# A change to a kernel

A Trainium2 kernel in Tile for eight cores. Each change is traced through the code before it is run; then its result is given, and at the end why.

## The inputs

From the reference program:

~~~python
D_MODEL = 1024
BATCH = 1
SEQ = 256
DEPTH = 1
HEAD_DIM = 64
N_DIFF_HEADS = D_MODEL // HEAD_DIM // 2
DIFF_QK_DIM = HEAD_DIM // 2
N_DIL_HEADS = D_MODEL // HEAD_DIM // 2
N_HEADS_TOTAL = N_DIFF_HEADS + N_DIL_HEADS
MIX_WIDTH = N_HEADS_TOTAL * HEAD_DIM
DIL_PATTERNS = ((128, 1), (512, 4), (2048, 16))
Q_BLOCK = 128
N_EXPERTS = 32
TOP_K = 4
D_FF = D_MODEL
SWIGLU_LIMIT = 7.0
SWIGLU_ALPHA = 1.702
MOE_BLOCK = 256
NORM_EPS = 1e-5
DIFF_Q_COLS = N_DIFF_HEADS * 2 * DIFF_QK_DIM
DIFF_K_COLS = N_DIFF_HEADS * 2 * DIFF_QK_DIM
DIFF_V_COLS = N_DIFF_HEADS * HEAD_DIM
DIL_Q_COLS = N_DIL_HEADS * HEAD_DIM
DIL_K_COLS = N_DIL_HEADS * HEAD_DIM
DIL_V_COLS = N_DIL_HEADS * HEAD_DIM
IN_COLS = DIFF_Q_COLS + DIFF_K_COLS + DIFF_V_COLS + DIL_Q_COLS + DIL_K_COLS + DIL_V_COLS
kernel_name = "hybrid_diffattn_dilated_moe_block"
_drawn_inputs = setup_float32
def setup_float32(seed: int = 0) -> dict:
    key = jax.random.key(0)
    ks = jax.random.split(key, 18)
    f32 = jnp.float32
    nrm = lambda k, shape, scale: jax.random.normal(k, shape, f32) * scale
    return {
        "x": nrm(ks[0], (BATCH, SEQ, D_MODEL), 1.0),
        "attn_norm_w": 1.0 + nrm(ks[1], (DEPTH, D_MODEL), 0.02),
        "w_in": nrm(ks[2], (DEPTH, D_MODEL, IN_COLS), D_MODEL ** -0.5),
        "diff_lambda_q1": nrm(ks[3], (DEPTH, DIFF_QK_DIM), 0.1),
        "diff_lambda_k1": nrm(ks[4], (DEPTH, DIFF_QK_DIM), 0.1),
        "diff_lambda_q2": nrm(ks[5], (DEPTH, DIFF_QK_DIM), 0.1),
        "diff_lambda_k2": nrm(ks[6], (DEPTH, DIFF_QK_DIM), 0.1),
        "diff_subln_w": 1.0 + nrm(ks[7], (DEPTH, HEAD_DIM), 0.02),
        "w_out": nrm(ks[8], (DEPTH, MIX_WIDTH, D_MODEL), MIX_WIDTH ** -0.5),
        "ffn_norm_w": 1.0 + nrm(ks[9], (DEPTH, D_MODEL), 0.02),
        "router_w": nrm(ks[10], (DEPTH, D_MODEL, N_EXPERTS), D_MODEL ** -0.5),
        "router_b": nrm(ks[11], (DEPTH, N_EXPERTS), 0.01),
        "w_gate_up": nrm(ks[12], (DEPTH, N_EXPERTS, D_MODEL, 2 * D_FF), D_MODEL ** -0.5),
        "b_gate_up": nrm(ks[13], (DEPTH, N_EXPERTS, 2 * D_FF), 0.01),
        "w_down": nrm(ks[14], (DEPTH, N_EXPERTS, D_FF, D_MODEL), D_FF ** -0.5),
        "b_down": nrm(ks[15], (DEPTH, N_EXPERTS, D_MODEL), 0.01),
        "final_norm_w": 1.0 + nrm(ks[16], (D_MODEL,), 0.02),
    }
def setup_float32(seed=0):
    import zlib
    import numpy as np
    out = dict(_drawn_inputs(seed))
    spreads = {}
    factors = {'b_gate_up': 8.0, 'b_down': 8.0, 'final_norm_w': 2.858}
    for name, (base, spread) in spreads.items():
        noise = np.random.default_rng([zlib.crc32(name.encode()), seed]).standard_normal(out[name].shape)
        drawn = base * np.exp(spread * noise) if base else spread * noise
        out[name] = __import__('jax').numpy.asarray(drawn.astype(out[name].dtype))
    for name, factor in factors.items():
        out[name] = (out[name] * factor).astype(out[name].dtype)
    return out
def setup_inputs():
    return {k: jnp.asarray(v).astype(jnp.bfloat16) for k, v in setup_float32(0).items()}
~~~

## The kernel

This version passes the check below. Lines that stand in the diff are not repeated here, as marked.

~~~python
import math
import ml_dtypes
import numpy as np
import concourse.bass as bass
import concourse.tile as tile
# ... lines 6 to 11 stand in the diff
SYNC_DEP = mybir.DependencyInfo(mybir.DependencyClass.Sync, mybir.DependencyReason.DATA)
CORES = ("core_a", "core_b", "hbm")
D = 1024
# ... lines 15 to 20 stand in the diff
NEG = -1e30
LAM_INIT = 0.8 - 0.6 * math.exp(0.0)
def input_shard_spec():
    return {
        "w_out": (None, None, CORES),
        "router_w": (None, CORES, None),
        "w_gate_up": (None, CORES, None, None),
        "b_gate_up": (None, CORES, None),
        "w_down": (None, CORES, None, None),
        "b_down": (None, CORES, None),
# ... lines 31 to 255 stand in the diff
            po = PA.tile([128, 256], F32, name="po", tag="ps")
# ... lines 257 to 265 stand in the diff
            nc.vector.tensor_scalar(rwf[:], rw[:], vecT[:, 17:18], None, ALU.mult)
            for i in range(2):
# ... lines 268 to 284 stand in the diff
        lg = M.tile([128, 66], F32, name="lg")
# ... lines 286 to 294 stand in the diff
        ex = M.tile([128, 2, 32], F32, name="ex")
        ge = M.tile([128, 2, 32], F32, name="ge")
        gs = M.tile([128, 2], F32, name="gs")
        rgs = M.tile([128, 2], F32, name="rgs")
        for i in range(2):
            nc.vector.scalar_tensor_tensor(logit[:, i, :], lg3[:, i, 0:32], r2[:, i:i + 1], rb[:], ALU.mult, ALU.add)
            nc.vector.max(out=m8[:, i, :], in_=logit[:, i, :])
        nc.vector.tensor_scalar(negm[:], m8[:, :, 0], -1.0, None, ALU.mult)
        for i in range(2):
            nc.scalar.activation(ex[:, i, :], logit[:, i, :], ACT.Exp, bias=negm[:, i:i + 1])
        for i in range(2):
            nc.vector.scalar_tensor_tensor(ge[:, i, :], logit[:, i, :], m8[:, i, 3:4], ex[:, i, :], ALU.is_ge, ALU.mult, accum_out=gs[:, i:i + 1])
# ... lines 307 to 317 stand in the diff
        sel = M.tile([128, 8, SLOTS], BF16, name="sel")
        selr = M.tile([128, 2, 4 * SLOTS], BF16, name="selr")
        nc.vector.tensor_tensor(sel[:], iota.unsqueeze(1).to_broadcast([128, 8, SLOTS]),
                                posm[:].rearrange("p i j -> p (i j)").unsqueeze(2).to_broadcast([128, 8, SLOTS]), ALU.is_equal)
        for i in range(2):
            nc.vector.tensor_scalar(selr[:, i, :], sel[:, 4 * i:4 * i + 4, :].rearrange("p j s -> p (j s)"), r2[:, i:i + 1], None, ALU.mult)
        xg = M.tile([128, 8, 4 * SLOTS], BF16, name="xg")
        for k in range(8):
            pg = PM.tile([128, 4 * SLOTS], F32, name=f"pg{k}", tag="ps")
            for i in range(2):
                nc.tensor.matmul(pg[:], lhsT=x2all[:, k, i, :], rhs=selr[:, i, :], start=(i == 0), stop=(i == 1))
            if k % 2 == 0:
                nc.vector.tensor_scalar(xg[:, k, :], pg[:], vecT[:, 8 + k:9 + k], None, ALU.mult)
            else:
                nc.scalar.activation(xg[:, k, :], pg[:], ACT.Copy, scale=vecT[:, 8 + k:9 + k])
        gg = M.tile([128, 2, 4], F32, name="gg")
        nc.vector.tensor_mul(gg[:], gl[:], rgs[:].unsqueeze(2).to_broadcast([128, 2, 4]))
        selg = M.tile([128, 8, SLOTS], BF16, name="selg")
        nc.vector.tensor_mul(selg[:], sel[:], gg[:].rearrange("p i j -> p (i j)").unsqueeze(2).to_broadcast([128, 8, SLOTS]))
# ... lines 337 to 359 stand in the diff
            act = M.tile([128, 8, SLOTS], BF16, name=f"act{j}", tag="act")
            fl = lambda t: t[:].rearrange("p f s -> p (f s)")
            nc.vector.tensor_scalar(g[:], fl(pgu[0]), LIMIT, None, ALU.min)
            nc.scalar.activation(sg[:], g[:], ACT.Sigmoid, scale=ALPHA)
            nc.vector.tensor_scalar(u[:], fl(pgu[1]), LIMIT, -LIMIT, ALU.min, ALU.max)
            nc.vector.scalar_tensor_tensor(u[:], u[:], 1.0, g[:], ALU.add, ALU.mult)
# ... lines 366 to 409 stand in the diff
~~~

## The check

Each version is built for the chip and then run in the instruction-level simulator with its race detector on. The run must end, and the outputs must be finite and agree with the reference within bounds. A version can fail by a data race, a semaphore race, a deadlock, NaN or inf, wrong values, a read of memory that it has not written, or a refusal by the build. The simulator fills memory that was never written with NaN and refuses most reads of bytes that still belong to an earlier tile. Tile gives a tile its slot at its first write; tiles of one tag take their slots in the order in which the code first writes them, while other ready work may be reordered; a deadlock over slots is found when the kernel is built.

## Change 1, to the kernel above

~~~diff
--- before.py
+++ after.py
@@ -6,6 +6,7 @@
 from concourse import mybir
 F32 = mybir.dt.float32
 BF16 = mybir.dt.bfloat16
+F16 = mybir.dt.float16
 ACT = mybir.ActivationFunctionType
 ALU = mybir.AluOpType
 AX = mybir.AxisListType
@@ -15,6 +16,7 @@
 T = 256
 NE_LOC = 4
 SLOTS = 64
+NBUF = 15
 EPS = 1e-5
 LIMIT = 7.0
 ALPHA = 1.702
@@ -31,225 +33,206 @@
     }
 def _tables():
     q = np.arange(128)[:, None]
-    dist, causal, lnm = [], [], []
+    slopes = 2.0 ** (-8.0 * np.arange(1, 17) / 16)
+    bias = np.zeros((8, 128, 768 + SLOTS), np.float32)
     for i in range(2):
-        k = np.arange(128 * (i + 1))[None, :]
-        d = (q + 128 * i) - k
+        n, o = 128 * (i + 1), 128 * i
+        d = (q + 128 * i) - np.arange(n)[None, :]
         ok = d >= 0
         m = (ok & (d <= 128)).astype(np.float64) + (ok & (d % 4 == 0)) + (ok & (d % 16 == 0))
-        dist.append(-d)
-        causal.append(np.where(ok, 0.0, NEG))
-        lnm.append(np.where(m > 0, np.log(np.maximum(m, 1)), NEG))
-    bf = ml_dtypes.bfloat16
-    cat = lambda xs: np.concatenate(xs, axis=1)
+        lnm = np.where(m > 0, np.log(np.maximum(m, 1)), 0.0)
+        for c in range(8):
+            bias[c, :, o:o + n] = np.where(ok, -slopes[2 * c] * d, NEG)
+            bias[c, :, 384 + o:384 + o + n] = np.where(m > 0, -slopes[2 * c + 1] * d + lnm, NEG)
+    bias[:, :, 768:] = np.arange(SLOTS, dtype=np.float32) - 512.0
     tri = (np.arange(128)[:, None] < np.arange(128)[None, :]).astype(np.float32)
-    blk = (np.arange(128)[:, None] % 32 == np.arange(128)[None, :] % 32).astype(np.float32)
-    iota = np.broadcast_to(np.arange(SLOTS, dtype=np.float32) - 512.0, (128, SLOTS))
-    cb = np.concatenate([cat(dist), cat(causal), tri, np.ones((128, 128))], axis=1).astype(bf)
-    cf = np.concatenate([cat(lnm), blk, iota], axis=1).astype(np.float32)
-    slopes = 2.0 ** (-8.0 * np.arange(1, 17) / 16)
-    sl = np.stack([slopes[0::2], slopes[1::2]], axis=1).astype(np.float32)
-    own = np.zeros((8, 128, 2, 32), np.float32)
-    for c in range(8):
-        for t in range(32):
-            own[c, (32 * c + t) % 128, (32 * c + t) // 128, t] = 1.0
-    return cb, cf, sl, own.reshape(8, 128, 64).astype(bf)
+    cb = np.concatenate([np.eye(128), tri], axis=1).astype(ml_dtypes.bfloat16)
+    return cb, bias
 def kernel(tc, ins, outs):
     nc = tc.nc
     out = outs[0]
-    cb_np, cf_np, sl_np, own_np = _tables()
-    ident_d = nc.inline_tensor(np.eye(128).astype(ml_dtypes.bfloat16), name="c_ident")
+    cb_np, bias_np = _tables()
     cb_d = nc.inline_tensor(cb_np, name="c_bf")
-    cf_d = nc.inline_tensor(cf_np, name="c_f32")
-    sl_d = nc.inline_tensor(sl_np, name="c_slope")
-    own_d = nc.inline_tensor(own_np, name="c_own")
+    bias_d = nc.inline_tensor(bias_np, name="c_bias")
     pid_sp = nc.sync.partition_id()
     pid_pool = nc.gpsimd.partition_id()
     pid_dve = nc.vector.partition_id()
     from contextlib import ExitStack
     with ExitStack() as st:
         P = st.enter_context(tc.sbuf_pool(name="persist", bufs=1))
-        W = st.enter_context(tc.sbuf_pool(name="weights", bufs=14))
-        mixall = P.tile([128, 8, 256], BF16, name="mixall")
+        W = st.enter_context(tc.sbuf_pool(name="weights", bufs=NBUF))
+        mixall = P.tile([128, 8, 256], F16, name="mixall")
         lgall = P.tile([128, 8, 66], F32, name="lgall")
         x2all = P.tile([128, 8, 2, 128], BF16, name="x2all")
         recv = P.tile([128, 8, 256], BF16, name="recv")
-        every = P.tile([128, 8, 256], BF16, name="every")
+        every = P.tile([128, 8, 260], BF16, name="every")
         cc = st.enter_context(tc.collective(
             replica_groups=[list(range(8))],
             shared_outs=[mixall[:], lgall[:], x2all[:], recv[:], every[:]],
             sems=5,
         ))
-        ident = P.tile([128, 128], BF16, name="ident")
-        cb = P.tile([128, 1024], BF16, name="cb")
-        cf = P.tile([128, 576], F32, name="cf")
-        sl = P.tile([128, 2], F32, name="sl")
-        own = P.tile([128, 2, 32], BF16, name="own")
+        cb = P.tile([128, 256], BF16, name="cb")
+        ones = P.tile([128, 128], BF16, name="ones")
+        half = P.tile([128, 2], F32, name="half")
         vec = P.tile([32, 128], BF16, name="vec")
         vecT = P.tile([128, 32], F32, name="vecT")
-        lamv = P.tile([128, 4, 32], BF16, name="lamv")
-        wo = P.tile([128, 8, 128], BF16, name="wo")
-        xs = P.tile([128, 2, 128], BF16, name="xs")
+        bias = P.tile([128, 768 + SLOTS], F32, name="bias")
         rw = P.tile([128, 32], BF16, name="rw")
         rb = P.tile([128, 32], BF16, name="rb")
-        fnw = P.tile([128, 256], BF16, name="fnw")
+        fnw = P.tile([128, 128], BF16, name="fnw")
         bgu = P.tile([128, 2048], BF16, name="bgu")
         bd = P.tile([128, 1024], BF16, name="bd")
-        rx = P.tile([128, 2], F32, name="rx")
-        dist = cb[:, 0:384]
-        causal = cb[:, 384:768]
-        tri = cb[:, 768:896]
-        ones = cb[:, 896:1024]
-        lnm = cf[:, 0:384]
-        blk = cf[:, 384:512]
-        iota = cf[:, 512:576]
+        x2res = P.tile([128, 2, 128], F32, name="x2res")
+        ident = cb[:, 0:128]
+        tri = cb[:, 128:256]
+        iota = bias[:, 768:768 + SLOTS]
+        def rsqrt_mean(dst, tmp, ssum, n):
+            nc.vector.tensor_scalar(tmp, ssum, 1.0 / n, EPS, ALU.mult, ALU.add)
+            nc.gpsimd.tensor_tensor(dst, tmp, half[:, 0:dst.shape[1]], ALU.pow)
         with tc.sbuf_pool(name="phase_a", bufs=1) as A, tc.psum_pool(name="psum_a", bufs=8) as PA:
             x = [A.tile([128, D], BF16, name=f"x{i}") for i in range(2)]
             wi = A.tile([128, 8, 6, 64], BF16, name="wi")
+            wo = A.tile([128, 8, 128], BF16, name="wo")
             xsrc = ins["x"][0].rearrange("(i p) d -> i p d", p=128)
             nc.sync.dma_start(out=x[0][:], in_=xsrc[0])
-            nc.scalar.dma_start(out=ident[:], in_=ident_d[:, :])
             nc.scalar.dma_start(out=x[1][:], in_=xsrc[1])
+            nc.scalar.dma_start(out=cb[:], in_=cb_d[:, :])
             wsrc = ins["w_in"][0].rearrange("(k p) (s e) -> p k s e", p=128, s=6)
-            for n, s in enumerate((0, 3, 1, 4, 2, 5)):
-                nc.sync.dma_start(out=wi[:, :, n, :], in_=wsrc[:, :, s, bass.ds(pid_sp * 64, 64)])
+            wdma = []
+            for n, s in ((2, 1), (3, 4), (0, 0), (1, 3), (4, 2), (5, 5)):
+                wdma.append(nc.sync.dma_start(out=wi[:, :, n, :], in_=wsrc[:, :, s, bass.ds(pid_sp * 64, 64)]))
             nc.gpsimd.memset(vec[:], 1.0)
+            nc.gpsimd.dma_start(out=bias[:], in_=bias_d[bass.ds(pid_pool, 1), :, :].rearrange("o p f -> p (o f)"))
             nc.gpsimd.dma_start(out=vec[0:8, :], in_=ins["attn_norm_w"][0].rearrange("(k p) -> k p", p=128))
             nc.gpsimd.dma_start(out=vec[8:16, :], in_=ins["ffn_norm_w"][0].rearrange("(k p) -> k p", p=128))
             nc.gpsimd.dma_start(out=vec[16:17, 0:64], in_=ins["diff_subln_w"][:, :])
             nc.gpsimd.dma_start(out=vec[17:18, :], in_=ins["ffn_norm_w"][:, bass.ds(pid_pool * 128, 128)])
-            nc.gpsimd.dma_start(out=cb[:], in_=cb_d[:, :])
-            nc.gpsimd.dma_start(out=cf[:], in_=cf_d[:, :])
-            nc.gpsimd.dma_start(out=sl[:], in_=sl_d[bass.ds(pid_pool, 1), :].partition_broadcast(128))
             for n, nm in enumerate(("q1", "k1", "q2", "k2")):
-                nc.gpsimd.dma_start(out=lamv[:, n, :], in_=ins[f"diff_lambda_{nm}"][0].partition_broadcast(128))
+                nc.gpsimd.dma_start(out=vec[18 + n:19 + n, 0:32], in_=ins[f"diff_lambda_{nm}"][:, :])
             nc.gpsimd.dma_start(out=wo[0:64, :, :], in_=ins["w_out"][0, 0:512, :].rearrange("(h r) n -> r h n", h=8))
             nc.gpsimd.dma_start(out=wo[64:128, :, :], in_=ins["w_out"][0, 512:1024, :].rearrange("(h r) n -> r h n", h=8))
-            nc.gpsimd.dma_start(out=xs[:], in_=ins["x"][0].rearrange("(i p) d -> p i d", p=128)[:, :, bass.ds(pid_pool * 128, 128)])
             nc.gpsimd.dma_start(out=rw[:], in_=ins["router_w"][0])
             nc.gpsimd.dma_start(out=rb[:], in_=ins["router_b"][0].partition_broadcast(128))
-            nc.gpsimd.dma_start(out=own[:], in_=own_d[bass.ds(pid_pool, 1), :, :].rearrange("o p f -> p (o f)"))
-            for q in range(4):
-                nc.gpsimd.dma_start(out=fnw[32 * q:32 * q + 32, :], in_=ins["final_norm_w"][256 * q:256 * q + 256].partition_broadcast(32))
-            for j in range(NE_LOC):
-                nc.gpsimd.dma_start(out=bgu[32 * j:32 * j + 1, :], in_=ins["b_gate_up"][0, j:j + 1, :])
-                nc.gpsimd.dma_start(out=bd[32 * j:32 * j + 1, :], in_=ins["b_down"][0, j:j + 1, :])
-            chunks = []
-            dmas = []
-            def load_chunk(src, shape, nm):
-                t = W.tile(shape, BF16, name=nm, tag="w")
-                d = nc.sync.dma_start(out=t[:], in_=src)
-                if len(dmas) >= 2:
-                    tc.add_manual_dep(d.ins, dmas[-2].ins.name, SYNC_DEP, reason="stream pacing")
+            dmas = [wdma[1], wdma[3]]
+            def load_chunk(src, shape, nm, tile_=None):
+                t = tile_ if tile_ is not None else W.tile([128, 4096], BF16, name=nm, tag="w")
+                v = t[:].rearrange("p (k n) -> p k n", k=shape[1])
+                d = nc.sync.dma_start(out=v, in_=src)
+                tc.add_manual_dep(d.ins, dmas[-2].ins.name, SYNC_DEP, reason="stream pacing")
                 dmas.append(d)
-                return t
+                return v
             wg, wd = [], []
             for j in range(NE_LOC):
                 gsrc = ins["w_gate_up"][0, j].rearrange("(c k p) n -> c p k n", p=128, k=2)
                 wg.append([load_chunk(gsrc[c], [128, 2, 2048], f"wg{j}_{c}") for c in range(4)])
-                dsrc = ins["w_down"][0, j].rearrange("(c k p) n -> c p k n", p=128, k=4)
-                wd.append([load_chunk(dsrc[c], [128, 4, 1024], f"wd{j}_{c}") for c in range(2)])
+                dsrc = ins["w_down"][0, j].rearrange("(k p) (h n) -> h p k n", p=128, h=2)
+                wd.append([load_chunk(dsrc[h], [128, 8, 512], f"wd{j}_{h}") for h in range(2)])
+            onesf = A.tile([32, 128], F32, name="onesf")
+            identh = A.tile([128, 128], F16, name="identh")
+            nc.vector.memset(onesf[:], 1.0)
+            nc.vector.memset(ones[:], 1.0)
+            nc.vector.memset(half[:], -0.5)
+            ssq = A.tile([128, 2], F32, name="ssq")
+            mx = A.tile([128, 2], F32, name="mx")
+            rx = A.tile([128, 2], F32, name="rx")
+            sqs = [A.tile([128, D], BF16, name=f"sqs{i}") for i in range(2)]
+            nc.vector.scalar_tensor_tensor(sqs[0][:], x[0][:], 1.0, x[0][:], ALU.mult, ALU.mult, accum_out=ssq[:, 0:1])
+            nc.scalar.activation(sqs[1][:], x[1][:], ACT.Square, accum_out=ssq[:, 1:2])
+            nc.vector.tensor_copy(identh[:], ident)
+            rsqrt_mean(rx[:], mx[:], ssq[:], D)
+            xs = A.tile([128, 2, 128], BF16, name="xs")
+            xn = [A.tile([128, D], F16, name=f"xn{i}") for i in range(2)]
+            xT = A.tile([128, 8, 256], F16, name="xT")
+            for i in range(2):
+                nc.vector.tensor_scalar(xn[i][:], x[i][:], rx[:, i:i + 1], None, ALU.mult)
+                nc.gpsimd.tensor_copy(xs[:, i, :], x[i][:, bass.ds(pid_pool * 128, 128)])
             pv = PA.tile([128, 32], BF16, name="pv", tag="ps")
             nc.tensor.transpose(pv[:], vec[:], ident[0:32, 0:32])
             nc.vector.tensor_copy(vecT[:], pv[:])
-            anw = lambda k: vecT[:, k:k + 1]
-            lam = A.tile([128, 4], F32, name="lam")
-            lscr = A.tile([128, 2, 32], F32, name="lscr")
-            nc.vector.tensor_mul(lscr[:], lamv[:].rearrange("p (a b) f -> p a b f", b=2)[:, :, 0, :], lamv[:].rearrange("p (a b) f -> p a b f", b=2)[:, :, 1, :])
-            nc.vector.tensor_reduce(out=lam[:, 0:2], in_=lscr[:], op=ALU.add, axis=AX.X)
-            nc.scalar.activation(lam[:, 2:4], lam[:, 0:2], ACT.Exp)
+            for i in range(2):
+                px = PA.tile([128, 8, 128], F16, name=f"px{i}", tag="ps")
+                for k in range(8):
+                    nc.tensor.transpose(px[:, k, :], xn[i][:, 128 * k:128 * k + 128], identh[:])
+                nc.vector.tensor_mul(xT[:, 0:5, 128 * i:128 * i + 128], px[:, 0:5, :], vecT[:, 0:5].unsqueeze(2).to_broadcast([128, 5, 128]))
+                for k in range(5, 8):
+                    nc.scalar.activation(xT[:, k, 128 * i:128 * i + 128], px[:, k, :], ACT.Copy, scale=vecT[:, k:k + 1])
+            lam = A.tile([128, 2], F32, name="lam")
+            lprod = A.tile([32, 2], F32, name="lprod")
+            lrow = vecT[0:32, 18:22].rearrange("p (a b) -> p a b", b=2)
+            nc.vector.tensor_mul(lprod[:], lrow[:, :, 0], lrow[:, :, 1])
+            plam = PA.tile([128, 2], F32, name="plam", tag="ps")
+            nc.tensor.matmul(plam[:], lhsT=onesf[:], rhs=lprod[:], start=True, stop=True)
+            nc.scalar.activation(lam[:], plam[:], ACT.Exp)
             neglam = A.tile([128, 1], F32, name="neglam")
-            nc.vector.scalar_tensor_tensor(neglam[:], lam[:, 3:4], -LAM_INIT, lam[:, 2:3], ALU.add, ALU.subtract)
-            bdiff = A.tile([128, 384], F32, name="bdiff")
-            bdil = A.tile([128, 384], F32, name="bdil")
-            nc.vector.scalar_tensor_tensor(bdiff[:], dist, sl[:, 0:1], causal, ALU.mult, ALU.add)
-            nc.vector.scalar_tensor_tensor(bdil[:], dist, sl[:, 1:2], lnm, ALU.mult, ALU.add)
+            nc.vector.scalar_tensor_tensor(neglam[:], lam[:, 1:2], -LAM_INIT, lam[:, 0:1], ALU.add, ALU.subtract)
             colscale = A.tile([128, 1], F32, name="colscale")
             nc.vector.memset(colscale[:], 1.0)
             nc.vector.tensor_scalar(colscale[0:64, :], vecT[0:64, 16:17], 1.0 - LAM_INIT, None, ALU.mult)
-            ssq = A.tile([128, 2], F32, name="ssq")
-            sqs = A.tile([128, D], BF16, name="sqs")
-            for i in range(2):
-                nc.scalar.activation(sqs[:], x[i][:], ACT.Square, accum_out=ssq[:, i:i + 1])
-            lnx = A.tile([128, 2], F32, name="lnx")
-            epst = P.tile([128, 1], F32, name="epst")
-            nc.vector.memset(epst[:], EPS)
-            nc.scalar.activation(lnx[:], ssq[:], ACT.Ln, bias=epst[:], scale=1.0 / D)
-            nc.scalar.activation(rx[:], lnx[:], ACT.Exp, scale=-0.5)
-            sc = A.tile([128, 2, 2], F32, name="sc")
-            nc.vector.tensor_scalar(sc[:, :, 0], rx[:], 32 ** -0.5, None, ALU.mult)
-            nc.vector.tensor_scalar(sc[:, :, 1], rx[:], 0.125, None, ALU.mult)
-            xT = A.tile([128, 8, 256], BF16, name="xT")
-            for i in range(2):
-                px = PA.tile([128, 8, 128], BF16, name=f"px{i}", tag="ps")
-                for k in range(8):
-                    nc.tensor.transpose(px[:, k, :], x[i][:, 128 * k:128 * k + 128], ident[:])
-                nc.vector.tensor_mul(xT[:, :, 128 * i:128 * i + 128], px[:], vecT[:, 0:8].unsqueeze(2).to_broadcast([128, 8, 128]))
             pq = PA.tile([128, 256], F32, name="pq", tag="ps")
             pk = PA.tile([128, 256], F32, name="pk", tag="ps")
+            qT = A.tile([128, 256], F16, name="qT")
+            kT = A.tile([128, 256], F16, name="kT")
             for (dst, s) in ((pk, 2), (pq, 0)):
                 for k in range(8):
                     nc.tensor.matmul(dst[:], lhsT=wi[:, k, s:s + 2, :].rearrange("p a b -> p (a b)"), rhs=xT[:, k, :], start=(k == 0), stop=(k == 7))
-            diag = A.tile([128, 2, 128], F32, name="diag")
-            onesf = A.tile([128, 128], F32, name="onesf")
-            nc.vector.memset(onesf[:], 1.0)
-            pr = PA.tile([128, 256], F32, name="pr", tag="ps")
-            for i in range(2):
-                nc.vector.tensor_scalar(diag[:, i, :], ident[:], rx[:, i:i + 1], None, ALU.mult)
-            nc.tensor.matmul(pr[:], lhsT=onesf[:], rhs=diag[:].rearrange("p i k -> p (i k)"), start=True, stop=True)
-            R = A.tile([128, 256], F32, name="R")
-            nc.scalar.copy(R[:], pr[:])
-            qT = A.tile([128, 256], BF16, name="qT")
-            kT = A.tile([128, 256], BF16, name="kT")
-            nc.vector.tensor_mul(kT[:], pk[:], R[:])
+            nc.vector.tensor_copy(kT[:], pk[:])
             nc.scalar.copy(qT[:], pq[:])
-            V = A.tile([128, 2, 128], BF16, name="V")
+            V = A.tile([128, 2, 128], F16, name="V")
             for i in range(2):
                 pvv = PA.tile([128, 128], F32, name=f"pvv{i}", tag="ps")
                 for k in range(8):
                     nc.tensor.matmul(pvv[:], lhsT=xT[:, k, 128 * i:128 * i + 128], rhs=wi[:, k, 4:6, :].rearrange("p a b -> p (a b)"), start=(k == 0), stop=(k == 7))
-                nc.vector.tensor_scalar(V[:, i, :], pvv[:], rx[:, i:i + 1], None, ALU.mult)
-            mixT_ps = PA.tile([128, 256], BF16, name="mixT_ps", tag="ps")
-            rows = ((0, 32), (32, 64), (64, 128))
+                nc.scalar.copy(V[:, i, :], pvv[:])
+            mixT = A.tile([128, 256], F16, name="mixT")
+            mixT_ps = PA.tile([128, 256], F16, name="mixT_ps", tag="ps")
+            tt, ee, ss, pds, pTs, mixs = [], [], [], [], [], []
             for i in range(2):
                 nk = 128 * (i + 1)
-                off = 128 * i
-                t = A.tile([128, 3, nk], F32, name=f"t{i}")
-                e = A.tile([128, 3, nk], BF16, name=f"e{i}")
-                stat = A.tile([128, 16], F32, name=f"stat{i}")
-                for m, (a, b) in enumerate(rows):
-                    ps = PA.tile([128, nk], F32, name=f"s{i}{m}", tag="ps")
-                    nc.tensor.matmul(ps[:], lhsT=qT[a:b, 128 * i:128 * i + 128], rhs=kT[a:b, 0:nk], start=True, stop=True)
-                    bias = (bdil if m == 2 else bdiff)[:, off:off + nk]
-                    nc.vector.scalar_tensor_tensor(t[:, m, :], ps[:], sc[:, i, (1 if m == 2 else 0):(2 if m == 2 else 1)], bias, ALU.mult, ALU.add)
-                nc.vector.tensor_reduce(out=stat[:, 0:3], in_=t[:], op=ALU.max, axis=AX.X, negate=True)
+                tt.append(A.tile([128, 3, nk], F32, name=f"t{i}"))
+                ee.append(A.tile([128, 3, nk], F16, name=f"e{i}"))
+                ss.append(A.tile([128, 16], F32, name=f"stat{i}"))
+                pds.append(A.tile([128, nk], F16, name=f"pd{i}"))
+                pTs.append(A.tile([128, 2, nk], F16, name=f"pT{i}"))
+                mixs.append(A.tile([128, 2, 64], F16, name=f"mix{i}"))
+            for i in (1, 0):
+                nk, off = 128 * (i + 1), 128 * i
+                t = tt[i]
+                psd = PA.tile([128, 2, nk], F32, name=f"sd{i}", tag="ps")
+                psl = PA.tile([128, nk], F32, name=f"sl{i}", tag="ps")
+                for m in range(2):
+                    nc.tensor.matmul(psd[:, m, :], lhsT=qT[32 * m:32 * m + 32, 128 * i:128 * i + 128], rhs=kT[32 * m:32 * m + 32, 0:nk], start=True, stop=True, skip_group_check=True)
+                nc.tensor.matmul(psl[:], lhsT=qT[64:128, 128 * i:128 * i + 128], rhs=kT[64:128, 0:nk], start=True, stop=True)
+                nc.vector.scalar_tensor_tensor(t[:, 0:2, :], psd[:], 32 ** -0.5, bias[:, off:off + nk].unsqueeze(1).to_broadcast([128, 2, nk]), ALU.mult, ALU.add)
+                nc.vector.scalar_tensor_tensor(t[:, 2, :], psl[:], 0.125, bias[:, 384 + off:384 + off + nk], ALU.mult, ALU.add)
+                nc.vector.tensor_reduce(out=ss[i][:, 0:3], in_=t[:], op=ALU.max, axis=AX.X, negate=True)
+            for i in (1, 0):
+                t, e, stat = tt[i], ee[i], ss[i]
                 for m in range(3):
                     nc.scalar.activation(e[:, m, :], t[:, m, :], ACT.Exp, bias=stat[:, m:m + 1], accum_out=stat[:, 3 + m:4 + m])
                 nc.vector.reciprocal(stat[:, 6:8], stat[:, 4:6])
                 nc.vector.tensor_scalar(stat[:, 8:9], stat[:, 6:7], stat[:, 3:4], neglam[:], ALU.mult, ALU.mult)
-                pd = A.tile([128, nk], BF16, name=f"pd{i}")
-                nc.vector.scalar_tensor_tensor(pd[:], e[:, 1, :], stat[:, 8:9], e[:, 0, :], ALU.mult, ALU.add)
+                nc.vector.scalar_tensor_tensor(pds[i][:], e[:, 1, :], stat[:, 8:9], e[:, 0, :], ALU.mult, ALU.add)
                 nc.vector.tensor_scalar(stat[:, 9:10], stat[:, 3:4], stat[:, 3:4], EPS, ALU.mult, ALU.mult)
-                pp = PA.tile([128, 2, nk], BF16, name=f"pp{i}", tag="ps")
-                for b in range(i + 1):
-                    nc.tensor.transpose(pp[:, 1, 128 * b:128 * b + 128], e[:, 2, 128 * b:128 * b + 128], ident[:])
-                for b in range(i + 1):
-                    nc.tensor.transpose(pp[:, 0, 128 * b:128 * b + 128], pd[:, 128 * b:128 * b + 128], ident[:])
-                pT = A.tile([128, 2, nk], BF16, name=f"pT{i}")
+            for i in (1, 0):
+                nk = 128 * (i + 1)
+                e, stat, pd, pT, mix = ee[i], ss[i], pds[i], pTs[i], mixs[i]
+                pp = PA.tile([128, 2, nk], F16, name=f"pp{i}", tag="ps")
+                for g, s in ((1, e[:, 2, :]), (0, pd[:])):
+                    for b in range(i + 1):
+                        nc.tensor.transpose(pp[:, g, 128 * b:128 * b + 128], s[:, 128 * b:128 * b + 128], identh[:])
                 nc.vector.tensor_copy(pT[:], pp[:])
                 U = PA.tile([128, 2, 64], F32, name=f"U{i}", tag="ps")
-                for g in range(2):
+                for g in (0, 1):
                     for b in range(i + 1):
                         nc.tensor.matmul(U[:, g, :], lhsT=pT[:, g, 128 * b:128 * b + 128], rhs=V[:, b, 64 * g:64 * g + 64], start=(b == 0), stop=(b == i))
-                scr = A.tile([128, 64], BF16, name=f"scr{i}")
+                scr = A.tile([128, 64], F32, name=f"scr{i}")
                 nc.scalar.activation(scr[:], U[:, 0, :], ACT.Square, accum_out=stat[:, 10:11])
-                nc.scalar.activation(stat[:, 11:12], stat[:, 10:11], ACT.Ln, bias=stat[:, 9:10], scale=1.0 / 64)
-                nc.scalar.activation(stat[:, 12:13], stat[:, 11:12], ACT.Exp, scale=-0.5)
-                mix = A.tile([128, 2, 64], BF16, name=f"mix{i}")
+                nc.vector.scalar_tensor_tensor(stat[:, 11:12], stat[:, 10:11], 1.0 / 64, stat[:, 9:10], ALU.mult, ALU.add)
+                nc.gpsimd.tensor_tensor(stat[:, 12:13], stat[:, 11:12], half[:, 0:1], ALU.pow)
                 nc.vector.tensor_scalar(mix[:, 1, :], U[:, 1, :], stat[:, 7:8], None, ALU.mult)
                 nc.vector.tensor_scalar(mix[:, 0, :], U[:, 0, :], stat[:, 12:13], None, ALU.mult)
-                nc.tensor.transpose(mixT_ps[:, 128 * i:128 * i + 128], mix[:].rearrange("p g d -> p (g d)"), ident[:])
-            mixT = A.tile([128, 256], BF16, name="mixT")
+            for i in (1, 0):
+                nc.tensor.transpose(mixT_ps[:, 128 * i:128 * i + 128], mixs[i][:].rearrange("p g d -> p (g d)"), identh[:])
             nc.vector.tensor_scalar(mixT[:], mixT_ps[:], colscale[:], None, ALU.mult)
             inc = cc.remote_dma_broadcast_einops(mixall[:], mixT[:], remote_sem=cc.sems[0], repeat="R p f -> S p R f")
             cc.wait_inc(cc.sems[0], inc, acquire=[mixall[:]])
@@ -257,9 +240,9 @@
             for k in range(8):
                 nc.tensor.matmul(po[:], lhsT=wo[:, k, :], rhs=mixall[:, k, :], start=(k == 0), stop=False)
             for i in range(2):
-                nc.tensor.matmul(po[:, 128 * i:128 * i + 128], lhsT=xs[:, i, :], rhs=ident[:], start=False, stop=(i == 1))
+                nc.tensor.matmul(po[:, 128 * i:128 * i + 128], lhsT=xs[:, i, :], rhs=ident, start=False, stop=(i == 1))
             x2T = A.tile([128, 256], F32, name="x2T")
-            nc.scalar.copy(x2T[:], po[:])
+            nc.vector.tensor_copy(x2T[:], po[:])
             x2b = A.tile([128, 2, 128], BF16, name="x2b")
             lgp = A.tile([128, 2, 33], F32, name="lgp")
             rwf = A.tile([128, 32], F32, name="rwf")
@@ -268,17 +251,21 @@
                 pt = PA.tile([128, 128], F32, name=f"pt{i}", tag="ps")
                 for k in range(8):
                     nc.tensor.matmul(pt[:], lhsT=mixall[:, k, 128 * i:128 * i + 128], rhs=wo[:, k, :], start=(k == 0), stop=False)
-                nc.tensor.matmul(pt[:], lhsT=ident[:], rhs=xs[:, i, :], start=False, stop=True)
+                nc.tensor.matmul(pt[:], lhsT=ident, rhs=xs[:, i, :], start=False, stop=True)
                 scr2 = A.tile([128, 128], BF16, name=f"scr2{i}")
                 nc.scalar.activation(scr2[:], pt[:], ACT.Square, accum_out=lgp[:, i, 32:33])
-                nc.vector.tensor_copy(x2b[:, i, :], pt[:])
                 pl = PA.tile([128, 32], F32, name=f"pl{i}", tag="ps")
                 nc.tensor.matmul(pl[:], lhsT=x2T[:, 128 * i:128 * i + 128], rhs=rwf[:], start=True, stop=True)
                 nc.vector.tensor_copy(lgp[:, i, 0:32], pl[:])
+                nc.scalar.copy(x2res[:, i, :], pt[:])
+                nc.vector.tensor_copy(x2b[:, i, :], pt[:])
             inc = cc.remote_dma_broadcast_einops(lgall[:], lgp[:].rearrange("p i n -> p (i n)"), remote_sem=cc.sems[1], repeat="R p f -> S p R f")
             inc2 = cc.remote_dma_broadcast_einops(x2all[:].rearrange("p r i d -> p r (i d)"), x2b[:].rearrange("p i d -> p (i d)"), remote_sem=cc.sems[2], repeat="R p f -> S p R f")
             cc.wait_inc(cc.sems[1], inc, acquire=[lgall[:]])
             cc.wait_inc(cc.sems[2], inc2, acquire=[x2all[:]])
+            nc.gpsimd.dma_start(out=bgu[0:128:32, :], in_=ins["b_gate_up"][0])
+            nc.gpsimd.dma_start(out=bd[0:128:32, :], in_=ins["b_down"][0])
+            nc.gpsimd.dma_start(out=fnw[:], in_=ins["final_norm_w"][bass.ds(pid_pool * 128, 128)].partition_broadcast(128))
         M = st.enter_context(tc.sbuf_pool(name="moe", bufs=1))
         PY = st.enter_context(tc.psum_pool(name="psum_y", bufs=1))
         PM = st.enter_context(tc.psum_pool(name="psum_m", bufs=4))
@@ -286,9 +273,8 @@
         nc.vector.tensor_reduce(out=lg[:], in_=lgall[:].rearrange("p r f -> p f r"), op=ALU.add, axis=AX.X)
         lg3 = lg[:].rearrange("p (i n) -> p i n", i=2)
         r2 = M.tile([128, 2], F32, name="r2")
-        lnr = M.tile([128, 2], F32, name="lnr")
-        nc.scalar.activation(lnr[:], lg3[:, :, 32], ACT.Ln, bias=epst[:], scale=1.0 / D)
-        nc.scalar.activation(r2[:], lnr[:], ACT.Exp, scale=-0.5)
+        mr = M.tile([128, 2], F32, name="mr")
+        rsqrt_mean(r2[:], mr[:], lg3[:, :, 32], D)
         logit = M.tile([128, 2, 32], F32, name="logit")
         m8 = M.tile([128, 2, 8], F32, name="m8")
         negm = M.tile([128, 2], F32, name="negm")
@@ -307,11 +293,13 @@
         nc.vector.reciprocal(rgs[:], gs[:])
         gl = M.tile([128, 2, 4], F32, name="gl")
         ml = M.tile([128, 2, 4], BF16, name="ml")
+        lo = M.tile([128, 2, 4], F32, name="lo")
+        nc.vector.tensor_copy(lo[:], logit[:, :, bass.ds(pid_dve * 4, 4)])
+        nc.vector.tensor_tensor(ml[:], lo[:], m8[:, :, 3:4].to_broadcast([128, 2, 4]), ALU.is_ge)
         nc.vector.tensor_copy(gl[:], ge[:, :, bass.ds(pid_dve * 4, 4)])
-        nc.vector.tensor_scalar(ml[:], gl[:], 0.0, None, ALU.is_gt)
         pp = PM.tile([128, 2, 4], F32, name="ppos", tag="ps")
         nc.tensor.matmul(pp[:, 0, :], lhsT=tri, rhs=ml[:, 0, :], start=True, stop=True)
-        nc.tensor.matmul(pp[:, 1, :], lhsT=ones, rhs=ml[:, 0, :], start=True, stop=False)
+        nc.tensor.matmul(pp[:, 1, :], lhsT=ones[:], rhs=ml[:, 0, :], start=True, stop=False)
         nc.tensor.matmul(pp[:, 1, :], lhsT=tri, rhs=ml[:, 1, :], start=False, stop=True)
         posm = M.tile([128, 2, 4], F32, name="posm")
         nc.vector.scalar_tensor_tensor(posm[:], ml[:], -512.0, pp[:], ALU.mult, ALU.add)
@@ -337,23 +325,24 @@
         ppt = PM.tile([SLOTS, 4, 256], BF16, name="ppt", tag="ps")
         for j in range(4):
             for i in range(2):
-                nc.tensor.transpose(ppt[:, j, 128 * i:128 * i + 128], selg[:, 4 * i + j, :], ident[:])
+                nc.tensor.transpose(ppt[:, j, 128 * i:128 * i + 128], selg[:, 4 * i + j, :], ident)
         PT = M.tile([SLOTS, 4, 256], BF16, name="PT")
         nc.scalar.copy(PT[:], ppt[:])
-        y = PY.tile([128, 8, 256], F32, name="y")
+        y = PY.tile([128, 2, 1024], F32, name="y")
+        yb = M.tile([128, 8, 2, 128], BF16, name="yb")
         for j in range(NE_LOC):
             b0 = 32 * j
-            pgu = []
+            pgu = [PM.tile([128, 8, SLOTS], F32, name=f"pgu{j}{h}", tag="ps") for h in range(2)]
             for h in range(2):
-                pz = PM.tile([128, 8, SLOTS], F32, name=f"pgu{j}{h}", tag="ps")
                 for f in range(8):
                     col = 1024 * h + 128 * f
-                    nc.tensor.matmul(pz[:, f, :], lhsT=bgu[b0:b0 + 1, col:col + 128], rhs=ones[b0:b0 + 1, 0:SLOTS], start=(f == 0), stop=False, skip_group_check=True)
-                for f in range(8):
-                    col = 1024 * h + 128 * f
-                    for k in range(8):
-                        nc.tensor.matmul(pz[:, f, :], lhsT=wg[j][k // 2][:, k % 2, col:col + 128], rhs=xg[:, k, SLOTS * j:SLOTS * j + SLOTS], start=False, stop=(k == 7), skip_group_check=True)
-                pgu.append(pz)
+                    nc.tensor.matmul(pgu[h][:, f, :], lhsT=bgu[b0:b0 + 1, col:col + 128], rhs=ones[b0:b0 + 1, 0:SLOTS], start=(f == 0), stop=False, skip_group_check=True)
+            for c in range(4):
+                for h in range(2):
+                    for f in range(8):
+                        col = 1024 * h + 128 * f
+                        for k in (2 * c, 2 * c + 1):
+                            nc.tensor.matmul(pgu[h][:, f, :], lhsT=wg[j][c][:, k % 2, col:col + 128], rhs=xg[:, k, SLOTS * j:SLOTS * j + SLOTS], start=False, stop=(k == 7), skip_group_check=True)
             g = M.tile([128, 8 * SLOTS], F32, name=f"g{j}", tag="g")
             u = M.tile([128, 8 * SLOTS], F32, name=f"u{j}", tag="u")
             sg = M.tile([128, 8 * SLOTS], F32, name=f"sg{j}", tag="sg")
@@ -366,44 +355,42 @@
             nc.vector.tensor_mul(fl(act), u[:], sg[:])
             dn = M.tile([SLOTS, D], BF16, name=f"dn{j}", tag="dn")
             for h in range(2):
+                cols = slice(512 * h, 512 * h + 512)
                 pdn = PM.tile([SLOTS, 512], F32, name=f"pdn{j}{h}", tag="ps")
-                nc.tensor.matmul(pdn[:], lhsT=ones[b0:b0 + 1, 0:SLOTS], rhs=bd[b0:b0 + 1, 512 * h:512 * h + 512], start=True, stop=False)
+                nc.tensor.matmul(pdn[:], lhsT=ones[b0:b0 + 1, 0:SLOTS], rhs=bd[b0:b0 + 1, cols], start=True, stop=False)
                 for f in range(8):
-                    nc.tensor.matmul(pdn[:], lhsT=act[:, f, :], rhs=wd[j][f // 4][:, f % 4, 512 * h:512 * h + 512], start=False, stop=(f == 7))
-                if h == 0:
-                    nc.vector.tensor_copy(dn[:, 0:512], pdn[:])
-                else:
-                    nc.scalar.copy(dn[:, 512:1024], pdn[:])
-            for r in range(8):
-                for q in range(4):
-                    nc.tensor.matmul(y[32 * q:32 * q + 32, r, :], lhsT=PT[:, j, 32 * r:32 * r + 32], rhs=dn[:, 256 * q:256 * q + 256],
-                                     start=(j == 0 and r % 2 == 0), stop=(j == 3), skip_group_check=True)
-        yb = M.tile([128, 8, 256], BF16, name="yb")
-        for b in range(4):
-            dst, src = yb[:, 2 * b:2 * b + 2, :], y[:, 2 * b:2 * b + 2, :]
-            if b % 2 == 0:
-                nc.vector.tensor_copy(dst, src)
-            else:
-                nc.scalar.copy(dst, src)
-        inc = cc.remote_dma_broadcast_einops(recv[:], yb[:], remote_sem=cc.sems[3], rearrange="R p S f -> S p R f")
+                    nc.tensor.matmul(pdn[:], lhsT=act[:, f, :], rhs=wd[j][h][:, f, :], start=False, stop=(f == 7))
+                nc.vector.tensor_copy(dn[:, 512 * h:512 * h + 256], pdn[:, 0:256])
+                nc.scalar.copy(dn[:, 512 * h + 256:512 * h + 512], pdn[:, 256:512])
+                for i in range(2):
+                    nc.tensor.matmul(y[:, i, cols], lhsT=PT[:, j, 128 * i:128 * i + 128], rhs=dn[:, cols],
+                                     start=(j == 0), stop=(j == NE_LOC - 1), skip_group_check=True)
+                if j == NE_LOC - 1:
+                    ysl = lambda i: (yb[:, 4 * h:4 * h + 4, i, :], y[:, i, cols].rearrange("p (s d) -> p s d", d=128))
+                    nc.vector.tensor_copy(*ysl(0))
+                    nc.scalar.copy(*ysl(1))
+        inc = cc.remote_dma_broadcast_einops(recv[:], yb[:].rearrange("p s i d -> p s (i d)"), remote_sem=cc.sems[3], rearrange="R p S f -> S p R f")
         cc.wait_inc(cc.sems[3], inc, acquire=[recv[:]])
         pf = PM.tile([128, 256], F32, name="pf", tag="ps")
-        for q in range(4):
-            for i in range(2):
-                nc.tensor.matmul(pf[32 * q:32 * q + 32, :], lhsT=own[:, i, :], rhs=x2all[:, 2 * q:2 * q + 2, i, :], start=(i == 0), stop=False, skip_group_check=True)
         for r in range(8):
-            nc.tensor.matmul(pf[:], lhsT=ident[:], rhs=recv[:, r, :], start=False, stop=(r == 7), skip_group_check=True)
-        fs = M.tile([128, 4], F32, name="fs")
+            nc.tensor.matmul(pf[:], lhsT=ident, rhs=recv[:, r, :], start=(r == 0), stop=(r == 7))
+        x3 = M.tile([128, 256], F32, name="x3")
+        msg = M.tile([128, 260], BF16, name="msg")
+        msgf = msg[:, 256:260].bitcast(F32)
         scr3 = M.tile([128, 256], BF16, name="scr3")
-        nc.scalar.activation(scr3[:], pf[:], ACT.Square, accum_out=fs[:, 0:1])
-        pb = PM.tile([128, 1], F32, name="pb", tag="ps")
-        nc.tensor.matmul(pb[:], lhsT=blk, rhs=fs[:, 0:1], start=True, stop=True)
-        nc.scalar.activation(fs[:, 1:2], pb[:], ACT.Ln, bias=epst[:], scale=1.0 / D)
-        nc.scalar.activation(fs[:, 2:3], fs[:, 1:2], ACT.Exp, scale=-0.5)
-        fin = M.tile([128, 256], BF16, name="fin")
-        nc.vector.scalar_tensor_tensor(fin[:], pf[:], fs[:, 2:3], fnw[:], ALU.mult, ALU.mult)
-        inc = cc.remote_dma_broadcast_einops(every[:], fin[:], remote_sem=cc.sems[4], repeat="R p f -> S p R f")
+        nc.vector.tensor_add(x3[:], pf[:], x2res[:].rearrange("p i d -> p (i d)"))
+        for i in range(2):
+            nc.scalar.activation(scr3[:, 128 * i:128 * i + 128], x3[:, 128 * i:128 * i + 128], ACT.Square, accum_out=msgf[:, i:i + 1])
+        nc.vector.tensor_mul(msg[:, 0:256].rearrange("p (i d) -> p i d", i=2), x3[:].rearrange("p (i d) -> p i d", i=2), fnw[:].unsqueeze(1).to_broadcast([128, 2, 128]))
+        inc = cc.remote_dma_broadcast_einops(every[:], msg[:], remote_sem=cc.sems[4], repeat="R p f -> S p R f")
         cc.wait_inc(cc.sems[4], inc, acquire=[every[:]])
-        odst = out[0].rearrange("(r t) (q f) -> q t r f", t=32, q=4)
-        for q in range(4):
-            (nc.sync if q % 2 == 0 else nc.scalar).dma_start(out=odst[q], in_=every[32 * q:32 * q + 32, :, :])
+        tot = M.tile([128, 2], F32, name="tot")
+        mt = M.tile([128, 2], F32, name="mt")
+        rt = M.tile([128, 2], F32, name="rt")
+        nc.vector.tensor_reduce(out=tot[:], in_=every[:, :, 256:260].bitcast(F32).rearrange("p r i -> p i r"), op=ALU.add, axis=AX.X)
+        rsqrt_mean(rt[:], mt[:], tot[:], D)
+        osb = [M.tile([128, 8, 128], BF16, name=f"osb{i}") for i in range(2)]
+        odst = out[0].rearrange("(i p) d -> i p d", p=128)
+        for i in range(2):
+            nc.vector.tensor_scalar(osb[i][:], every[:, :, 128 * i:128 * i + 128], rt[:, i:i + 1], None, ALU.mult)
+            (nc.sync if i == 0 else nc.scalar).dma_start(out=odst[i], in_=osb[i][:].rearrange("p r d -> p (r d)"))
~~~

### Trace

1. Hunks in diff order:
 - Constants: `F16`, `NBUF = 15`.
 - `_tables`: one per-core fp32 `bias` table (8, 128, 832) and a bf16 `cb` [128, 256] replace the old constants.
 - Persist pool: `mixall` becomes F16, `every` widens to 260; `ones`, `half`, `bias`, `x2res` are new; `fnw` is 128 wide.
 - Loads: `wi` order, `vec` rows 18..21, chunk views, pacing seeds.
 - Phase A: `ALU.pow` on GpSimd, `xn`, F16 `px`/`xT`, `plam`; scores move from three PSUM tiles per `i` to `psd` [128, 2, nk] plus `psl`.
 - After attention: `x2res`; late loads of `bgu`, `bd`, `fnw`.
 - Router: `lo`, `ml`. MoE: `pgu` order, `y` [128, 2, 1024], `wd` split by output half.
 - Tail: `recv` sum, `msg` with an fp32 pair, final norm after the broadcast. Five collective semaphores, as before.

2. Tables. For i=0, `o:o+n` is 0:128; for i=1 it is 128:384. The reader uses `off = 128 * i`, and the dilated half starts at 384. Masked entries get `NEG`; others get minus slope times distance, plus `lnm` for dilated. Columns 768:832 hold s-512, and `posm` gives pos-512 for chosen tokens, so `sel` still matches. Each core takes its row with `bass.ds(pid_pool, 1)`. The layout agrees.

3. SBUF space. Persist is 4096+2112+4096+4096+4160 for the shared tiles, plus about 12064 for the rest: near 30.6 KB. Weights are 15 x 8192 = 122880 bytes. Phase A is about 41 KB. The total is near 194.5 KB against about 212,800 bytes. `moe` needs about 31 KB after phase A closes. Space is not a problem.

4. Weight stream. `dmas = [wdma[1], wdma[3]]`, so chunk 0 waits for `wdma[1]`, chunk 1 for `wdma[3]`, chunk 2 for chunk 0, and chunk 23 for chunk 21. All edges point backward. Chunk 15 needs slot 0, released when expert 0's c=0 matmuls end; of the weight chunks those need only chunk 0. Could the sync queue, held at chunk 15, block them? The `wi` and `x[0]` loads precede it there, and the printed late loads are on GpSimd. Expert 0's release needs nothing queued behind it. No cycle appears.

5. `wd` indices. `dsrc[h]` is "(k p) (h n) -> h p k n" with k=8, n=512; `wd[j][h][:, f, :]` is rows 128f+p, columns 512h onward. `act[:, f, :]` holds the same 128f+p. Right.

6. Lambda. `vec` rows 18..21 become `vecT` columns 18..21, partitions 0..31. `lrow` pairs (q1,k1), (q2,k2); `onesf` [32, 128] sums 32 products to every partition. `neglam` keeps its old expression. Bytes above column 32 of those rows are 1.0 from the memset and are not read by `lrow`.

7. Norms. `nc.gpsimd.tensor_tensor(dst, tmp, half..., ALU.pow)` has SBUF operands only, so GpSimd's PSUM ban is not met. `half` is memset to -0.5 earlier, and the bases are sums of squares plus a positive term. The Trainium skill does not say whether pow is offered there; nothing printed refuses it.

8. Dtypes. `wi` BF16 meets `xT` F16, and `wo` BF16 meets `mixall` F16. Both are 16-bit; no stated rule rejects the mix. The transposes into `px`, `pp` and `mixT_ps` write F16 from F16 with `identh`. Ranges are modest: normalized `xn`, exponentials at most 1.

9. Scores, first trip i=1, nk=256. `psd` takes 2 x 256 x 4 = 2048 bytes: exactly one bank. The writes are:
 `nc.tensor.matmul(psd[:, m, :], lhsT=qT[32 * m:32 * m + 32, ...], rhs=kT[32 * m:32 * m + 32, 0:nk], start=True, stop=True, skip_group_check=True)`.
 For m=0 the operands start at partition 0, K=32; for m=1 at partition 32, K=32. First question: does the second `start` spoil the first group? It clears bits, not data, and group 0 is complete with `stop=True`. The values survive that.

10. Second question: may the two matmuls touch the bank together? The Trainium skill's TensorE page says the row tile follows from where `lhsT`/`rhs` start, and that different row groups run concurrently, starting about 4 ns apart. So m=0 is row tile 0 and m=1 is row tile 32, one tiling mode, both writing 128 partitions. The PSUM page says different row tiles may not access one bank at the same time and that software must synchronize; measured on one bank x quadrant, it raises `PSUM_COLLISION`.

11. Does anything order them? Both are on TensorE, back to back in the `for m in range(2)` loop. Tile gives two TensorE instructions queue order only, which is not enough across row tiles of one tiling mode in one bank; a PSUM tile for each row tile would keep them apart. The code adds no semaphore or manual dependency. `skip_group_check=True` is not an ordering. The removed code used `PA.tile([128, nk], F32, name=f"s{i}{m}", tag="ps")`, one bank per m. For i=0 `psd` is 1024 bytes, still one bank for both. `psl` (rows 64:128) has its own tile, so it is clear. The conflict stands.

12. Is the same shape elsewhere? The `pgu` bias matmuls use K=1 at partition 32j, all one row tile per expert; the later matmuls use all 128 rows, not another row tile of the same mode. `U`, `pf` and `po` use K=128, and `y` uses K=64 from partition 0 throughout. Only `psd` mixes row tiles.

13. PSUM slots. PA tiles of tag `ps` are one bank each, and every tile has early readers; `mixT_ps` takes its slot only at its final transposes. `y` takes four banks and PM four: eight in all. With two `pgu` and two `pdn` per expert, the next `pgu` waits on finished readers. No slot cycle.

14. `y`. Each (i, h) is its own bank, started only at j=0. `yb[:, 4h:4h+4, i, :]` receives columns 512h+128s+d, which are rank 4h+s's slab. After the exchange `recv[:, R, :]` is (i d); `x2res` is token by own column in the same order. The sum is consistent.

15. Tail. `msg[:, 256:260].bitcast(F32)` starts at byte 512, aligned, and row pitch 520 divides by 4. Both `msgf` columns and the body are written before the broadcast. The reduction over r gives [128, 2]. Output rows are 128i+p. The copied fp32 bits could look like bf16 NaN where the broadcast reads `msg` as BF16; every read after the copy is as F32.

16. Late loads. `bgu[0:128:32, :]` steps partitions in dim 0, four rows for four experts, matching rows 32j. `fnw` takes this core's 128 columns. `lo` and `m8` give the top-4 mask without the old `gl > 0` test. These close.

17. Weighing. The one fault found is the pair of row-tile matmuls into the bank of `psd`, met in the first score step and adjacent on every schedule that keeps the printed TensorE order. Whether the simulator models row-tile concurrency is one remaining doubt, the fp32 bits in the BF16 `msg` another; everything else closed. The forecast is a PSUM bank conflict between the two `psd` writes.

Verdict before the run: it fails with a data race (chance of passing: 45 in 100).

### Result

The version failed with a data race.

~~~text
concourse.bass_interp.WorkerRaceCondition: Worker process crashed during simulation: 1 (exit code 1), 2 (exit code 1), 3 (exit code 1), 4 (exit code 1), 5 (exit code 1), 6 (exit code 1), 7 (exit code 1), 8 (exit code 1)
Worker 1 raised bass_rust.PsumBankConflict: PSUM bank conflict (core 0): PE WRITE(sd1_327) and the earlier PE WRITE(sd1_327) both use PSUM bank 0, partitions 0-31, and nothing orders them: the earlier instruction is PE instruction #101 and engine PE is only synchronized with PE instructions through #67. PSUM collision: two Tensor Engine matmuls from different row tiles (stationary operands at SBUF partitions 0 and 32, tiling mode 32x128) write the same PSUM bank quadrant (partitions 0-127 and 0-127) without ordering. The PE array runs different row tiles of one tiling mode concurrently; on trn [cut]
Prior Instruction I-329 :  PE Matmult wait:S[DVE_88]>=17 out=[dt.float32@sd1_327_set:[[512, 128], [1, 256]]] in=[dt.float16@kT_273_set:[[256, 32], [1, 256]], dt.float16@qT_272_set+128:[[256, 32], [1, 128]]] start_tensor_calc=True stop_tensor_calc=True tile_size=(32, 128) tile_position=(0, 0) ldweights=False  layer=timed_kernel
Current Instruction I-330 :  PE Matmult out=[dt.float32@sd1_327_set+256:[[512, 128], [1, 256]]] in=[dt.float16@kT_273_set+8192:[[256, 32], [1, 256]], dt.float16@qT_272_set+8320:[[256, 32], [1, 128]]] start_tensor_calc=True stop_tensor_calc=True tile_size=(32, 128) tile_position=(32, 0) ldweights=False  update:S[PE_88]+=2 layer=timed_kernel
Prior Instruction Traceback:
File "kernel.py", line 203, in kernel
nc.tensor.matmul(psd[:, m, :], lhsT=qT[32 * m:32 * m + 32, 128 * i:128 * i + 128], rhs=kT[32 * m:32 * m + 32, 0:nk], start=True, stop=True, skip_group_check=True)
~~~

## Why change 1 failed

Another version passed the same check. Against the failing version (the hunks that bear on the fault; 2 others are left out):

~~~diff
--- before.py
+++ after.py
@@ -197,12 +197,13 @@
             for i in (1, 0):
                 nk, off = 128 * (i + 1), 128 * i
                 t = tt[i]
-                psd = PA.tile([128, 2, nk], F32, name=f"sd{i}", tag="ps")
+                psd = [PA.tile([128, nk], F32, name=f"sd{i}{m}", tag="ps") for m in range(2)]
                 psl = PA.tile([128, nk], F32, name=f"sl{i}", tag="ps")
                 for m in range(2):
-                    nc.tensor.matmul(psd[:, m, :], lhsT=qT[32 * m:32 * m + 32, 128 * i:128 * i + 128], rhs=kT[32 * m:32 * m + 32, 0:nk], start=True, stop=True, skip_group_check=True)
+                    nc.tensor.matmul(psd[m][:], lhsT=qT[32 * m:32 * m + 32, 128 * i:128 * i + 128], rhs=kT[32 * m:32 * m + 32, 0:nk], start=True, stop=True)
                 nc.tensor.matmul(psl[:], lhsT=qT[64:128, 128 * i:128 * i + 128], rhs=kT[64:128, 0:nk], start=True, stop=True)
-                nc.vector.scalar_tensor_tensor(t[:, 0:2, :], psd[:], 32 ** -0.5, bias[:, off:off + nk].unsqueeze(1).to_broadcast([128, 2, nk]), ALU.mult, ALU.add)
+                for m in range(2):
+                    nc.vector.scalar_tensor_tensor(t[:, m, :], psd[m][:], 32 ** -0.5, bias[:, off:off + nk], ALU.mult, ALU.add)
                 nc.vector.scalar_tensor_tensor(t[:, 2, :], psl[:], 0.125, bias[:, 384 + off:384 + off + nk], ALU.mult, ALU.add)
                 nc.vector.tensor_reduce(out=ss[i][:, 0:3], in_=t[:], op=ALU.max, axis=AX.X, negate=True)
             for i in (1, 0):
~~~

The message names the pair: PE instructions I-329 and I-330, both writing `sd1_327` in PSUM bank 0. In trip i=1 `psd` is [128, 2, 256] fp32: 2 x 256 x 4 = 2048 bytes per partition, one whole bank. The loop `for m in range(2)` fills its halves from `qT[32 * m:32 * m + 32, ...]`, so the first matmul sits at tile position (0, 0) and the second at (32, 0), in one 32x128 mode. Different row tiles run concurrently, and PE was synchronized only through #67 while the earlier write is #101. Disjoint columns do not help.

The rule stands in both message and Trainium skill (PSUM page): different row tiles may not write one bank quadrant at once, and software must keep them apart. Queue order is not enough. `skip_group_check=True` orders nothing.

The original kernel had the same row slices but one tile per m, `name=f"s{i}{m}"`, and two live tiles never share a bank. The repair restores this with `psd = [PA.tile(...) for m in range(2)]` and writes to `psd[m][:]`, a cure rather than a silencing.

A chip would be harmed: the page measured error 1004 from four fp32 columns per matmul, and these write 256.

The trace in hindsight. The forecast was right. Steps 9 to 11 decided it: one bank for `psd`, row tiles 0 and 32, and only queue order between them. 

The result settles step 17's doubt whether the simulator models row-tile concurrency: it does. Steps 7 and 8 rested on no printed refusal of `ALU.pow` on GpSimd and of BF16 against F16 operands. The build went through, and the score matmuls that raced already depend on a GpSimd pow (through `rx`) and on BF16 `wi` against F16 `xT`.

Step 15's doubt, fp32 sums carried in the BF16 `msg`, stays open in this version: not run, since the race came first.

To carry over. When matmuls with small K are merged into one PSUM tile, compare the start partitions of their stationary operands: different row tiles of one tiling mode must not write one bank quadrant unordered, even for disjoint columns, because TensorE queue order does not separate them; separate banks are one cure.
